# A change to a kernel

A Trainium2 kernel in raw Bass. Each change is traced through the code before it is run; then its result is given, and at the end why.

## The inputs

From the reference program:

~~~python
D_MODEL = 1024
BATCH = 1
SEQ = 1024
DEPTH = 1
ATTN_HEADS = 16
ATTN_KV_HEADS = 4
ATTN_HEAD_DIM = 64
ATTN_GROUPS = ATTN_HEADS // ATTN_KV_HEADS
ATTN_WIDTH = ATTN_HEADS * ATTN_HEAD_DIM
ATTN_KV_WIDTH = ATTN_KV_HEADS * ATTN_HEAD_DIM
WINDOW = 128
ATTN_BLOCK = 128
MLSTM_HEADS = 8
MLSTM_QK_DIM = 64
MLSTM_V_DIM = 128
MLSTM_QK_WIDTH = MLSTM_HEADS * MLSTM_QK_DIM
MLSTM_V_WIDTH = MLSTM_HEADS * MLSTM_V_DIM
MLSTM_CHUNK = 64
CONV_WIDTH = 4
FORGET_BIAS_LO = 3.0
FORGET_BIAS_HI = 6.0
M_INIT = -1e30
RMS_EPS = 1e-6
SPLIT_SIZES = (ATTN_WIDTH, ATTN_KV_WIDTH, ATTN_KV_WIDTH, ATTN_WIDTH,
               MLSTM_QK_WIDTH, MLSTM_QK_WIDTH, MLSTM_V_WIDTH, MLSTM_HEADS, MLSTM_HEADS,
               MLSTM_V_WIDTH, MLSTM_V_WIDTH, D_MODEL, D_MODEL)
SPLIT_IDX = tuple(sum(SPLIT_SIZES[:i + 1]) for i in range(len(SPLIT_SIZES) - 1))
PROJ_WIDTH = sum(SPLIT_SIZES)
F_GATE_OFFSET = sum(SPLIT_SIZES[:8])
kernel_name = 'hybrid_swa_sink_mlstm_gated_merge'
def setup_inputs(seed: int = 0) -> dict:
    key = jax.random.key(seed)
    ks = jax.random.split(key, 12)
    nrm = jax.random.normal
    x = nrm(ks[0], (BATCH, SEQ, D_MODEL), jnp.float32)
    norm_w = 1.0 + 0.02 * nrm(ks[1], (DEPTH, D_MODEL), jnp.float32)
    w_in = nrm(ks[2], (DEPTH, D_MODEL, PROJ_WIDTH), jnp.float32) * (D_MODEL ** -0.5)
    b_in = 0.01 * nrm(ks[3], (DEPTH, PROJ_WIDTH), jnp.float32)
    b_in = b_in.at[:, F_GATE_OFFSET:F_GATE_OFFSET + MLSTM_HEADS].add(
        jnp.linspace(FORGET_BIAS_LO, FORGET_BIAS_HI, MLSTM_HEADS, dtype=jnp.float32))
    attn_sinks = 0.5 * nrm(ks[4], (DEPTH, ATTN_HEADS), jnp.float32)
    conv_w = nrm(ks[5], (DEPTH, CONV_WIDTH, 2 * MLSTM_QK_WIDTH), jnp.float32) * (CONV_WIDTH ** -0.5)
    conv_b = 0.01 * nrm(ks[6], (DEPTH, 2 * MLSTM_QK_WIDTH), jnp.float32)
    mlstm_norm_w = 1.0 + 0.02 * nrm(ks[7], (DEPTH, MLSTM_V_WIDTH), jnp.float32)
    w_branch_attn = nrm(ks[8], (DEPTH, ATTN_WIDTH, D_MODEL), jnp.float32) * (ATTN_WIDTH ** -0.5)
    w_branch_mlstm = nrm(ks[9], (DEPTH, MLSTM_V_WIDTH, D_MODEL), jnp.float32) * (MLSTM_V_WIDTH ** -0.5)
    w_out = nrm(ks[10], (DEPTH, D_MODEL, D_MODEL), jnp.float32) * (D_MODEL ** -0.5)
    final_norm_w = 1.0 + 0.02 * nrm(ks[11], (D_MODEL,), jnp.float32)
    return {'x': x, 'norm_w': norm_w, 'w_in': w_in, 'b_in': b_in, 'attn_sinks': attn_sinks,
            'conv_w': conv_w, 'conv_b': conv_b, 'mlstm_norm_w': mlstm_norm_w,
            'w_branch_attn': w_branch_attn, 'w_branch_mlstm': w_branch_mlstm,
            'w_out': w_out, 'final_norm_w': final_norm_w}
def setup_inputs(seed=0):
    import zlib
    import numpy as np
    out = dict(_drawn_inputs(seed))
    spreads = {}
    factors = {'norm_w': 6.757,
     'attn_sinks': 200.0,
     'conv_b': 64.0,
     'mlstm_norm_w': 110.849,
     'final_norm_w': 22.621}
    for name, (base, spread) in spreads.items():
        noise = np.random.default_rng([zlib.crc32(name.encode()), seed]).standard_normal(out[name].shape)
        drawn = base * np.exp(spread * noise) if base else spread * noise
        out[name] = __import__('jax').numpy.asarray(drawn.astype(out[name].dtype))
    for name, factor in factors.items():
        out[name] = (out[name] * factor).astype(out[name].dtype)
    return out
~~~

## The kernel

This version passes the check below. Parts that the changes do not touch are left out, as marked.

~~~python
import concourse.bass as bass
from concourse import mybir
from contextlib import ExitStack
F32 = mybir.dt.float32
F32R = mybir.dt.float32r
BF16 = mybir.dt.bfloat16
I8 = mybir.dt.int8
ALU = mybir.AluOpType
ACT = mybir.ActivationFunctionType
AXX = mybir.AxisListType.X
ds = bass.ds
P = 128
D = 1024
T = 1024
KT = D // P
# ... lines 16 to 18 left out
MH, MK, MV = 8, 64, 128
PAIRS = MH // 2
EPS = 1e-6
NEG = -1e30
BANK = 512
KB = 1024
# ... lines 25 to 32 left out
KH = KT // 2
PRODUCT = KH * TERMS
PAIR = 7 * PRODUCT
WPAIRS = 32
BPAIRS = KT // 2
SPAIRS = WPAIRS + BPAIRS
# ... lines 39 to 58 left out
def final(i, count):
    return isinstance(i, int) and i == count - 1
# ... lines 61 to 64 left out
def chunk_at(pairs, c, half):
    each = (pairs * PAIR - PAIR - 24 - 56) // (2 * NB)
    return PAIR + 24 + each * 15 * (2 * c + half) // 16
def chunks_end(pairs):
    return PAIR + 24 + (pairs * PAIR - PAIR - 24 - 56) // (2 * NB) * 2 * NB
def build(nc, x, norm_w, w_in, b_in, sinks, conv_w, conv_b, mnorm_w, wba, wbm, w_out, fnorm_w, out):
    ctx = ExitStack()
# ... lines 72 to 77 stand in the diff
        EV_AT = W_AT + 34 * KB
        M_AT = EV_AT + 8 * KB
# ... lines 80 to 93 left out
        h22, s1, s4 = h_block("h22", 4), h_block("s1", 5), h_block("s4", 6)
# ... lines 95 to 105 left out
        BLOCKS = (h11, s2, h12, s3, h22, s1, s4)
# ... lines 107 to 113 left out
        w11 = at("w11", W_AT, [P, KH, P])
        w21 = at("w21", W_AT + 2 * KB, [P, KH, P])
        w12 = at("w12", W_AT + 4 * KB, [P, KH, P])
        w22 = at("w22", W_AT + 6 * KB, [P, KH, P])
        t1 = at("t1", W_AT + 8 * KB, [P, KH, P])
        t2 = at("t2", W_AT + 10 * KB, [P, KH, P])
        t4 = at("t4", W_AT + 12 * KB, [P, KH, P])
# ... lines 121 to 123 left out
        ring2, ring3, ring4 = ring(2, 14), ring(3, 18), ring(4, 22)
        ring0, ring1 = ring(0, 26), ring(1, 30)
# ... lines 126 to 135 left out
        ev = at("ev", EV_AT, [P, 2, T])
# ... lines 137 to 208 left out
        us_hi = sb("us_hi", [P, BANK], F32R)
        x_early = at("x_early", kept[0], [P, T])
        c_rows = [sb("c_rows0", [P, T]), at("c_rows1", M_AT + 16416, [P, T])]
        ps = ctx.enter_context(nc.psum_tensor("ps", [P, 8, BANK], F32))
# ... lines 213 to 215 left out
        UM_POOL = 3
# ... lines 217 to 219 left out
        scr_k = nc.dram_tensor("k_scratch", [KV, HD, T], F32).ap()
        scr_v = nc.dram_tensor("v_scratch", [KV, P, NB, HD], F32).ap()
        scr_c = nc.dram_tensor("c_scratch", [MH, T], F32).ap()
        scr_if = nc.dram_tensor("gates_scratch", [2, MH, T], F32).ap()
        scr_end = nc.dram_tensor("ends_scratch", [2, MH * NB, 1], F32).ap()
        scr_before = nc.dram_tensor("before_scratch", [MH, NB], F32).ap()
        scr_decay = nc.dram_tensor("decay_scratch", [MH * NB, 1], F32).ap()
# ... lines 227 to 233 stand in the diff
        scr_g = nc.dram_tensor("gm_scratch", [KT, P, T], F32).ap()
        params_in = sem("params_in")
# ... lines 236 to 253 left out
        s_hi = sem("s_hi")
# ... lines 255 to 266 left out
        w21_in = sem("w21_in")
        w12_in = sem("w12_in")
        w22_in = sem("w22_in")
        sum_made = sem("sum_made")
        w1_hi = sem("w1_hi")
        w2_hi = sem("w2_hi")
        w3_hi = sem("w3_hi")
        w4_hi = sem("w4_hi")
        w5_hi = sem("w5_hi")
        w6_hi = sem("w6_hi")
        w7_hi = sem("w7_hi")
        w1_ready = sem("w1_ready")
        w2_ready = sem("w2_ready")
        w3_ready = sem("w3_ready")
        w4_ready = sem("w4_ready")
        w5_ready = sem("w5_ready")
        w6_ready = sem("w6_ready")
        w7_ready = sem("w7_ready")
        p1_done = sem("p1_done")
        p2_done = sem("p2_done")
        p3_done = sem("p3_done")
        p4_done = sem("p4_done")
        p5_done = sem("p5_done")
        p6_done = sem("p6_done")
        p7_done = sem("p7_done")
        a_copied = sem("a_copied")
        b_out = sem("b_out")
        c_out = sem("c_out")
        c11_out = sem("c11_out")
        c12_out = sem("c12_out")
        c21_out = sem("c21_out")
        c22_out = sem("c22_out")
# ... lines 299 to 344 left out
        us_made = sem("us_made")
        us_out = sem("us_out")
        u_in = [sem(f"u_in{n}") for n in range(7)]
        u_hi = sem("u_hi")
        u_split = sem("u_split")
# ... lines 350 to 369 left out
        passed = sem("passed")
# ... lines 371 to 373 left out
        def token_half(h):
            return slice(h * BANK, (h + 1) * BANK)
# ... lines 376 to 381 left out
        def y_part(o, j, h, half=True):
# ... lines 383 to 389 left out
        def roots(o, tiles):
            first = 0 if o % 2 else 4
# ... lines 392 to 411 left out
        def product_bank(q, third):
            if third is None:
                return (BANK_A, BANK_B, BANK_C, BANK_D, BANK_A, BANK_B, BANK_C)[q]
            return THIRDS[(7 * third + q) % 3]
# ... lines 416 to 432 left out
        wba_cols = wba.rearrange("(k p) n -> p k n", p=P)
# ... lines 434 to 438 left out
        def _(sp):
# ... lines 440 to 510 left out
            def mlstm_weights(p):
# ... lines 512 to 519 left out
                sp.sem_inc(passed, 1)
                for j in range(2):
                    sp.dma_start(ev[:, j, :], scr_u[ds(p + KH * j, 1)].rearrange("a p n -> p (a n)")).then_inc(us_in, 16)
                pair_weights(i + 3, GM0 + 2 * P * p, GM0 + P + 2 * P * p)
                if not final(p, PAIRS):
                    pair_weights(i + 4, MQ0 + P + P * p, MK0 + P + P * p)
            ended(sp, PAIRS, mlstm_weights)
# ... lines 527 to 541 stand in the diff
                if n in (0, 2, 4):
                    half, rows = ((0, 0), None, (0, 1), None, (1, 1))[n]
                    src = scr_u[KH * rows:KH * rows + KH, :, token_half(half)]
                else:
# ... lines 546 to 559 stand in the diff
            def second_branch_weights(t):
                sp.dma_start(w_raw[slot(t)][:], wbm_cols[:, :, (t - BM) * P:(t - BM + 1) * P]).then_inc(w_in_sem[slot(t)], 16)
            def u_block(n):
                sp.dma_start(UM_f[:, n, 1], scr_m[2 * n:2 * n + 2].rearrange("a p n -> p a n")).then_inc(u_in[n], 16)
            sp.wait_ge(mu_out, 16 * PAIRS)
            sp.wait_ge(w3_ready, SPAIRS)
# ... lines 566 to 570 left out
            def weights(t0, tiles):
                cols = [c if isinstance(c, int) else sp.snap(c) for _, _, c in tiles]
                need = [n if isinstance(n, int) else sp.snap(n) for n in (t0 + j - 1 for j, _, _ in tiles)]
                for (j, src, _), c, n in zip(tiles, cols, need):
                    sp.wait_ge(w_split, n)
                    sp.sem_inc(passed, 1)
                    s = slot(BM + j)
                    sp.dma_start(w_raw[s][:], src[:, :, ds(c, P)]).then_inc(w_in_sem[s], 16)
            def output_weights(blocks):
                for half, dst in blocks:
                    first = BANK if dst in (f_o21, f_o22) else 0
                    sp.dma_start(dst[:], wo_rows[:, KH * half:KH * half + KH, first:first + BANK]).then_inc(wo_in, 16)
            sp.wait_ge(p4_done, SPAIRS)
            sp.wait_ge(p5_done, SPAIRS)
            sp.wait_ge(p3_done, SPAIRS)
# ... lines 586 to 632 left out
        def _(pool):
# ... lines 634 to 652 left out
            pool.sem_inc(consts_made, 1)
            def split(src, hi, lo):
                nc.gpsimd.tensor_tensor(hi, src, zero_col[:].to_broadcast(list(src.shape)), ALU.add)
                pool.drain()
                nc.gpsimd.tensor_tensor(lo, src, hi.bitcast(F32), ALU.subtract).then_inc(w_split, 1)
# ... lines 658 to 662 left out
            def add(dst, a, b, op=ALU.add):
                return nc.gpsimd.tensor_tensor(flat(dst), flat(a), flat(b), op)
            def low(raw_or_sum, ring_slot):
                hi, lo = ring_slot
                return nc.gpsimd.tensor_tensor(flat(lo[:]), flat(raw_or_sum[:]), flat(hi[:]).bitcast(F32), ALU.subtract)
            pool.wait_ge(first_w_hi, 1)
            for part, made in ((slice(0, KH), first_w_lo), (slice(KH, KT), w_split)):
                nc.gpsimd.tensor_tensor(flat(w_lo[0][:, part, :]), flat(w_raw[0][:, part, :]),
                                        flat(w_hi[0][:, part, :]).bitcast(F32), ALU.subtract).then_inc(made, 1)
            pool.wait_ge(w_in_sem[GATES], landed(GATES))
            split(gate_raw, w_hi[GATES][:, :, 0:P // 2], w_hi[GATES][:, :, P // 2:P])
            pool.wait_ge(x_norm, NB)
            split_tile(2, 2)
# ... lines 676 to 720 stand in the diff
                nc.gpsimd.tensor_tensor(a22, a21, a22, ALU.add)
                nc.gpsimd.tensor_tensor(a21, a11, a21, ALU.subtract)
                pool.drain()
                nc.gpsimd.tensor_tensor(a11, a22, a11, ALU.subtract)
                pool.drain()
                nc.gpsimd.tensor_tensor(a12, a12, a11, ALU.subtract).then_inc(us_made, 1)
            weights_of_pair(0)
            with pool.Fori(1, WPAIRS - 3) as i:
# ... lines 729 to 748 stand in the diff
            def split_tiles(i):
                for j in range(2):
# ... lines 751 to 763 left out
            o_sum(o_t1, 0, 1, 0, 0, 0, every).then_inc(sum_made, 1)
            pool.wait_ge(w1_hi, SPAIRS + 1)
            sub(o_ring[0][1][:], merged_part(0, 0, 0), o_ring[0][0][:].bitcast(F32)).then_inc(w1_ready, 1)
# ... lines 767 to 773 left out
            o_sum(o_t2, 1, 1, None, o_t1, 0, late).then_inc(sum_made, 1)
            o_sum(o_t3, 1, 1, 0, 1, 0, late).then_inc(sum_made, 1)
            pool.drain()
            o_sum(o_t4, 1, 0, None, o_t2, 0, late).then_inc(sum_made, 1)
            pool.wait_ge(w6_hi, SPAIRS + 1)
# ... lines 779 to 800 left out
        def _(pe):
# ... lines 802 to 909 left out
            def product_2(i, lo, hi, third):
# ... lines 911 to 914 left out
                if hi == PRODUCT:
                    mm.then_inc(p2_done, 1)
            def product_7(i, lo, hi, third):
                if lo == 0:
                    pe.wait_ge(w7_ready, i + 1)
                    if third is None:
                        until(pe, c_out, i)
                    else:
                        pe.wait_ge(a_copied, i + 1)
                mm = terms(product_bank(3, third), ring3, s3, lo, hi)
                if hi == PRODUCT:
                    mm.then_inc(p7_done, 1)
            def product_4(i, lo, hi, third):
                if lo == 0:
                    pe.wait_ge(w4_ready, i + 1)
                    pe.wait_ge(a_copied if third is None else b_out, i + 1)
                mm = terms(product_bank(4, third), ring0, h22, lo, hi)
                if hi == PRODUCT:
                    mm.then_inc(p4_done, 1)
            def product_5(i, lo, hi, third):
                if lo == 0:
                    pe.wait_ge(w5_ready, i + 1)
                    pe.wait_ge(b_out if third is None else c11_out, i + 1)
                mm = terms(product_bank(5, third), ring1, s1, lo, hi)
                if hi == PRODUCT:
                    mm.then_inc(p5_done, 1)
            def product_3(i, lo, hi, third):
                if lo == 0:
                    pe.wait_ge(w3_ready, i + 1)
                    pe.wait_ge(c11_out if third is None else c_out, i + 1)
                mm = terms(product_bank(6, third), ring4, s4, lo, hi)
# ... lines 946 to 959 stand in the diff
            pe.wait_ge(s_ready, 3)
            pairs(0, PRODUCT, 2 * PRODUCT)
            turn_attention_v(1)
            pairs(0, 2 * PRODUCT, 5 * PRODUCT)
            turn_gates()
            pairs(0, 5 * PRODUCT, 6 * PRODUCT)
            pe.wait_ge(s_ready, 4)
            pairs(0, 6 * PRODUCT, PAIR)
            def scores(n):
                for j in range(2):
                    for half in range(2):
                        first = n * P if n == 0 else (n - 1) * P + 64 * half
# ... lines 972 to 980 left out
            def attention_step(g):
                i0 = 1 + 3 * g
# ... lines 983 to 1047 left out
            def mlstm_step(p):
                i0 = 13 + 5 * p
# ... lines 1050 to 1117 left out
                more(count * PAIR)
            def turn_h(p):
                pe.wait_ge(m_h, p + 1)
                for j in range(2):
                    for c in range(NB):
                        mm = nc.tensor.transpose(ps[:, X[2 * j + c // 4], (c % 4) * P:(c % 4 + 1) * P],
# ... lines 1124 to 1132 stand in the diff
                    pairs(WPAIRS + 1, 3 * PRODUCT, PAIR)
                else:
                    pairs(WPAIRS + a, 0, PAIR)
            def branch(t, s, part, first=None, freed=False, highs=None):
                pe.wait_ge(w_split, t + 1)
                pe.wait_ge(tile_out, t - 1)
                for m in range(MMS):
# ... lines 1140 to 1160 left out
                    mm = nc.tensor.matmul(ps[:, 2 * s + b, :], w[:, k, :], part(k)[(0, 1, 0)[term]][:, token_half(b)],
# ... lines 1162 to 1164 left out
                mm.then_inc(tile_done, 1)
            def um_landed(k):
# ... lines 1167 to 1175 stand in the diff
                branch(BM + 2 * i, 1, um_part, None if later(i) else um_landed, highs=None if later(i) else um_high)
                if not later(i):
                    pe.wait_ge(c12_out, SPAIRS)
                branch(BM + 1 + 2 * i, 0, um_part, None, final(i, KT // 2))
            ended(pe, KT // 2, branch_m_step)
            def output_pair(o):
                i = SPAIRS + o
                bank_a, bank_b, bank_c, bank_d = O_BANKS[o % 2]
                def w2_rest():
                    pe.wait_ge(w2_ready, i + 2)
                pe.wait_ge(w1_ready, i + 1)
# ... lines 1187 to 1190 left out
                if o >= 2:
                    pe.wait_ge(c12_out, i - 1)
                terms(bank_a, o_ring[0], o11, 0, PRODUCT).then_inc(p1_done, 1)
                if o == 0:
                    pe.wait_ge(w2_ready, i + 1)
                    terms(bank_c, o_ring[2], o12, 0, PRODUCT, late=w2_rest).then_inc(p2_done, 1)
                pe.wait_ge(w6_ready, i + 1)
                terms(bank_b, o_ring[1], o_s2, 0, PRODUCT).then_inc(p6_done, 1)
                if o:
                    pe.wait_ge(w2_ready, i + 2)
                    terms(bank_c, o_ring[2], o12, 0, PRODUCT).then_inc(p2_done, 1)
                pe.wait_ge(w4_ready, i + 1)
                pe.wait_ge(a_copied, i + 1)
# ... lines 1204 to 1229 left out
        def _(act):
# ... lines 1231 to 1270 left out
            def high(ring_slot, raw_or_sum):
# ... lines 1272 to 1382 left out
            def attention_step(g):
                i0 = 1 + 3 * g
# ... lines 1385 to 1428 left out
                for n in range(NB + 3):
# ... lines 1430 to 1461 left out
                    if n == (7 if final(g, KV) else 9):
                        act.wait_ge(u_half, g + 1)
                        act.dma_start(scr_u[ds(2 * g, 2)].rearrange("a p n -> p a n")[:, :, token_half(0)],
                                      silu_z[:, :, token_half(0)]).then_inc(u_half_out, 16)
# ... lines 1466 to 1469 left out
                act.dma_start(scr_u[ds(2 * g, 2)].rearrange("a p n -> p a n")[:, :, token_half(1)],
                              silu_z[:, :, token_half(1)]).then_inc(u_out, 16)
# ... lines 1472 to 1480 left out
            def mlstm_step(p):
                i0 = 13 + 5 * p
                last = final(p, PAIRS)
# ... lines 1484 to 1491 stand in the diff
                            act.wait_ge(gm_out, 16 * p)
                        else:
                            act.wait_ge(ga_out, 16 * KV)
                    after(q, i0, ev_part(0, 0))
# ... lines 1496 to 1502 left out
                def after_o(q):
                    if q == 0:
                        act.wait_ge(m_conv, 2 * (p + 1))
                    after(q, i0 + 2, raw_part(0, 0))
                def after_gm(q):
                    if q == 0:
                        act.drain()
# ... lines 1510 to 1516 stand in the diff
                            block_high(n)
                def after_next(q):
# ... lines 1519 to 1521 left out
                    after(q, i0 + 4, raw_part(0, 0))
# ... lines 1523 to 1535 left out
                def tanh_z(m):
                    j, h = m % 2, m // 2
                    if m == 0:
                        act.drain()
                        act.wait_ge(c12_out, i0 + 2)
# ... lines 1541 to 1563 left out
                if later(p):
                    act.dma_start(scr_m[ds(2 * p - 2, 2)].rearrange("a p n -> p a n"), mz[:]).then_inc(mu_out, 16)
# ... lines 1566 to 1578 left out
                def sum_squares(c):
# ... lines 1580 to 1584 left out
                        ins = A(junk[:], v1[:, c, j, 0:MV], ACT.Square, scale=den_inv[:, c, j:j + 1],
                                accum_out=sumsq[:, 2 * c + j:2 * c + j + 1])
# ... lines 1587 to 1602 stand in the diff
                        m = c - 1
                        act.wait_ge(m_prod, 8 * p + c)
                        act.wait_ge(m_state, 8 * p + m)
                        for j in range(2):
                            ins = A(inter[:, j, :], inter_ps(slice(0, P), j), ACT.Copy, scale=tok_gate[:, m, 1, j:j + 1])
# ... lines 1608 to 1617 left out
                        load_c_rows(p + 1)
                    if c > 1:
# ... lines 1620 to 1625 stand in the diff
                sum_squares(NB - 1).then_inc(m_sumsq, 1)
                retire(chunks_end(count) + 20)
                if not last:
                    head_roots(p)
                retire(count * PAIR)
# ... lines 1631 to 1635 left out
            def store_gm(p):
                act.drain()
                act.wait_ge(c12_out, 13 + 5 * p + 4)
                act.dma_start(scr_g[ds(2 * p, 2)].rearrange("a p n -> p a n"), ev[:]).then_inc(gm_out, 16)
            def block_high(n):
                act.wait_ge(u_in[n], 16)
                A(BLOCKS[n][0][:], u_raw[n][:], ACT.Copy).then_inc(u_hi, 1)
            ended(act, PAIRS, mlstm_step)
            act.wait_ge(ga_out, 16 * KV)
            def gate_row(j, stored, k):
                act.dma_start(ev[:, j, :], stored[ds(k, 1)].rearrange("a p n -> p (a n)")).then_inc(gate_in[j], 16)
            def gate_tanh_of(j, n):
                act.wait_ge(gate_in[j], 16 * n)
                A(ev[:, j, :], ev[:, j, :], ACT.Tanh, scale=0.5).then_inc(gate_tanh, 1)
            def first_high(t):
                s = slot(t)
                act.wait_ge(w_in_sem[s], landed(t))
                A(w_hi[s][:], w_raw[s][:], ACT.Copy).then_inc(first_w_hi, 1)
            for a in range(BPAIRS):
                i, last = WPAIRS + a, a == BPAIRS - 1
                for q in range(7):
                    if q == 0 and a == 0:
                        act.wait_ge(m_prod, NB * PAIRS)
                    if q == 0 and a == 1:
                        act.wait_ge(mz_used, 6 * PAIRS)
# ... lines 1661 to 1672 stand in the diff
                            act.wait_ge(a_gated, 2 * a)
                        for j in range(2):
                            gate_row(j, scr_a, ROWS_OF[a][j])
                    if q == 1 and a == 2:
                        act.wait_ge(mu_ready, PAIRS)
                        act.dma_start(scr_m[KT - 2:KT].rearrange("a p n -> p a n"), mz[:]).then_inc(mu_out, 16)
                    if q == 4 and last:
                        act.wait_ge(w6_ready, SPAIRS)
                        act.wait_ge(w5_ready, SPAIRS)
                        first_high(BM)
                        for k in range(KT):
                            act.wait_ge(u_in[k // 2], 32)
                            A(um_part(k)[0], um_full(k), ACT.Copy).then_inc(u_hi, 1)
# ... lines 1686 to 1688 left out
                    if q == 6:
                        if last:
                            act.wait_ge(p3_done, SPAIRS)
# ... lines 1692 to 1694 left out
            def output_high(hi, f):
                A(hi[:], f[:], ACT.Copy).then_inc(wo_hi_ready, 1)
# ... lines 1697 to 1855 left out
        def _(dve):
# ... lines 1857 to 1981 left out
            def attention_step(g):
                i0 = 1 + 3 * g
# ... lines 1984 to 2057 left out
                for n in range(NB + 3):
# ... lines 2059 to 2079 left out
                    if n == (6 if final(g, KV) else 8):
# ... lines 2081 to 2084 left out
                        dve.sem_inc(u_half, 1)
# ... lines 2086 to 2092 left out
            def mlstm_step(p):
                i0 = 13 + 5 * p
# ... lines 2095 to 2105 left out
                def after_mz(q):
# ... lines 2107 to 2110 left out
                            dve.wait_ge(scores_done, NB * KV)
                    after(q, i0 + 1, (R_MZ + 2 * p, R_MZ + 2 * p + 1), mz_dest)
# ... lines 2113 to 2121 stand in the diff
                def retire(position):
                    for q in range(done[0], position // PRODUCT):
# ... lines 2124 to 2170 left out
                def branch_sums():
                    dve.wait_ge(us_in, 32 * (p + 1))
                    dve.sem_inc(passed, 1)
                    a11, a21, a12, a22 = [ev[:, j, token_half(h)] for j in range(2) for h in range(2)]
                    V.tensor_tensor(a22, a21, a22, ALU.add)
                    V.tensor_tensor(a21, a11, a21, ALU.subtract)
                    dve.drain()
# ... lines 2178 to 2187 stand in the diff
                    num = ps[:, X[2], 0:2 * (MV + 1)]
# ... lines 2189 to 2191 left out
                    if c < NB - 1:
                        first, second = [state_ps(slice(0, P), half) for half in range(2)]
# ... lines 2194 to 2211 left out
                for c in range(NB + 1):
# ... lines 2213 to 2215 left out
                    if c < NB:
# ... lines 2217 to 2223 left out
                                                  tok_gate[:, c, 2, j:j + 1], 0.5, ALU.mult, ALU.mult)
# ... lines 2225 to 2234 stand in the diff
                            silu_z_part(z_chunks.index(c))
                            dve.drain()
                        if c in (6, 7) and not last:
# ... lines 2238 to 2269 left out
            def block_low(n):
                dve.wait_ge(u_hi, n + 1)
                V.tensor_tensor(BLOCKS[n][1][:], u_raw[n][:], BLOCKS[n][0][:].bitcast(F32), ALU.subtract).then_inc(u_split, 1)
            ended(dve, PAIRS, mlstm_step)
            def gated_a(a, j):
                n = ROWS_OF[a][j]
                dve.wait_ge(gate_tanh, 2 * a + j + 1)
# ... lines 2277 to 2283 stand in the diff
                for q in range(7):
                    after(q, i, (None, None), a_part(a))
# ... lines 2286 to 2292 stand in the diff
                            normalised_h(PAIRS - 1)
                    elif q in (1, 2):
                        gated_a(a - 1, q - 1)
                    if a == 1 and q == 4:
                        gated_h(PAIRS - 1)
# ... lines 2298 to 2307 left out
            def first_low_2(part):
                V.tensor_tensor(o_ring[2][1][:, part, :], merged_part(1, 0, 0)[:, part, :],
                                o_ring[2][0][:, part, :].bitcast(F32), ALU.subtract).then_inc(w2_ready, 1)
            for n in range(KT):
                i, j = divmod(n, 2)
                last = n == KT - 1
                if n == 1:
                    dve.wait_ge(wo_in, 16 * 4)
                    V.tensor_tensor(f_s1[:], f_o21[:], f_o22[:], ALU.add).then_inc(wo_sum, 1)
                    V.tensor_tensor(f_s3[:], f_o11[:], f_o21[:], ALU.subtract).then_inc(wo_sum, 1)
# ... lines 2318 to 2495 left out
~~~

## The check

Each version is built for the chip and then run in the instruction-level simulator with its race detector on. The run must end, and the outputs must be finite and agree with the reference within bounds. A version can fail by a data race, a semaphore race, a deadlock, NaN or inf, wrong values, a read of memory that it has not written, or a refusal by the build. The simulator fills memory that was never written with NaN and refuses most reads of bytes that still belong to an earlier tile.

## Change 1, to the kernel above

~~~diff
--- before.py
+++ after.py
@@ -72,6 +72,7 @@
     with ctx:
         def sem(name):
             return ctx.enter_context(nc.semaphore(name))
+        US_FIRST, US_ALL = 48, 80
         BASE = 16512
         H_AT = BASE
         W_AT = H_AT + 112 * KB
@@ -227,7 +228,7 @@
         scr_u = nc.dram_tensor("u_scratch", [KT, P, T], F32).ap()
         scr_m = nc.dram_tensor("m_scratch", [KT, P, T], F32).ap()
         scr_us = nc.dram_tensor("u_sums_scratch", [2, 2, KH, P, BANK], F32).ap()
-        scr_uh = nc.dram_tensor("u_sum_high_scratch", [KH, P, BANK], F32).ap()
+        scr_uh = nc.dram_tensor("u_sum_high_scratch", [2, KH, P, BANK], F32).ap()
         scr_s = nc.dram_tensor("s_scratch", [2, P, KH, BANK], F32).ap()
         scr_split = nc.dram_tensor("s_split_scratch", [2, 2, P, KH, BANK], F32).ap()
         scr_a = nc.dram_tensor("ga_scratch", [KT, P, T], F32).ap()
@@ -527,15 +528,21 @@
             def branch_weights(a):
                 n, (n1, n2) = WPAIRS + a, ROWS_OF[a]
                 first, second = slice(n1 * P, (n1 + 1) * P), slice(n2 * P, (n2 + 1) * P)
+                def lower_left():
+                    sp.wait_ge(sum_made, 4 * n)
+                    sp.wait_ge(w2_ready, n)
+                    sp.dma_start(w21[:], wba_cols[:, KH:KT, first]).then_inc(w21_in, 16)
                 sp.wait_ge(w1_ready, n)
                 sp.dma_start(w11[:], wba_cols[:, 0:KH, first]).then_inc(w11_in, 16)
-                sp.wait_ge(w2_ready, n)
-                sp.dma_start(w21[:], wba_cols[:, KH:KT, first]).then_inc(w21_in, 16)
+                if a != 1:
+                    lower_left()
                 if a == 0:
                     sp.wait_ge(p1_done, WPAIRS)
                     tokens_block(0)
                 sp.wait_ge(w7_ready, n)
                 sp.dma_start(w12[:], wba_cols[:, 0:KH, second]).then_inc(w12_in, 16)
+                if a == 1:
+                    lower_left()
                 sp.wait_ge(w3_ready, n)
                 sp.dma_start(w22[:], wba_cols[:, KH:KT, second]).then_inc(w22_in, 16)
             def tokens_block(n):
@@ -546,14 +553,16 @@
                     j, h = {1: (0, 0), 3: (0, 1), 5: (1, 1), 6: (1, 0)}[n]
                     src = scr_us[j, h]
                 into = u_raw[n][:]
-                if n == 6:
-                    sp.dma_start(s4[0][:].bitcast(F32), scr_uh.rearrange("k p n -> p k n")).then_inc(u_in[n], 16)
-                    into = s4[1][:].bitcast(F32)
+                if n >= 5:
+                    high, into = BLOCKS[n][0][:].bitcast(F32), BLOCKS[n][1][:].bitcast(F32)
+                    sp.dma_start(high, scr_uh[6 - n].rearrange("k p n -> p k n")).then_inc(u_in[n], 16)
                 sp.dma_start(into, src.rearrange("k p n -> p k n")).then_inc(u_in[n], 16)
             branch_weights(0)
-            sp.wait_ge(us_out, 32 * PAIRS)
+            sp.wait_ge(us_out, US_ALL * (PAIRS - 1) + US_FIRST)
             for n, done in ((1, p6_done), (2, p2_done), (3, p7_done), (4, p4_done), (5, p5_done), (6, p3_done)):
                 sp.wait_ge(done, WPAIRS)
+                if n == 5:
+                    sp.wait_ge(us_out, US_ALL * PAIRS)
                 tokens_block(n)
             for a in range(1, BPAIRS):
                 branch_weights(a)
@@ -676,45 +685,84 @@
             pool.wait_ge(tile_done, 2)
             split_tile(3, 1)
             split_tile(4, 0)
-            def sums(i, hook=None):
+            def first_sum(i):
                 pool.drain()
                 pool.wait_ge(w11_in, 16 * i + 16)
                 pool.wait_ge(w12_in, 16 * i + 16)
                 add(t1[:], w12[:], w11[:], ALU.subtract).then_inc(sum_made, 1)
                 pool.drain()
+            def second_sum(i):
                 pool.wait_ge(w22_in, 16 * i + 16)
                 add(t2[:], w22[:], t1[:], ALU.subtract).then_inc(sum_made, 1)
+            def third_sum():
                 add(w12[:], w22[:], w12[:], ALU.subtract).then_inc(sum_made, 1)
+            def fourth_sum(i):
+                pool.wait_ge(w21_in, 16 * i + 16)
+                add(t4[:], w21[:], t2[:], ALU.subtract).then_inc(sum_made, 1)
+            def low_1(i):
+                pool.wait_ge(w1_hi, i + 1)
+                low(w11, ring0).then_inc(w1_ready, 1)
+            def low_2(i):
+                pool.wait_ge(w2_hi, i + 1)
+                low(w21, ring2).then_inc(w2_ready, 1)
+            def low_3(i):
+                pool.wait_ge(w3_hi, i + 1)
+                low(w22, ring4).then_inc(w3_ready, 1)
+            def low_4(i):
+                pool.wait_ge(w4_hi, i + 1)
+                low(t4, ring0).then_inc(w4_ready, 1)
+            def low_5(i):
+                pool.wait_ge(w5_hi, i + 1)
+                low(t1, ring1).then_inc(w5_ready, 1)
+            def low_6(i):
+                pool.wait_ge(w6_hi, i + 1)
+                low(t2, ring1).then_inc(w6_ready, 1)
+            def low_7(i):
+                pool.wait_ge(w7_hi, i + 1)
+                low(w12, ring3).then_inc(w7_ready, 1)
+            def sums(i, hook=None):
+                first_sum(i)
+                second_sum(i)
+                third_sum()
                 if hook is not None:
                     hook()
                 if later(i):
-                    pool.wait_ge(w1_hi, i + 1)
-                    low(w11, ring0).then_inc(w1_ready, 1)
-                pool.wait_ge(w6_hi, i + 1)
-                low(t2, ring1).then_inc(w6_ready, 1)
-                pool.wait_ge(w21_in, 16 * i + 16)
-                add(t4[:], w21[:], t2[:], ALU.subtract).then_inc(sum_made, 1)
+                    low_1(i)
+                low_6(i)
+                fourth_sum(i)
             pool.wait_ge(w1_hi, 1)
             low(w11, ring0).then_inc(w1_ready, 1)
             pool.wait_ge(tile_done, 4)
             sums(0)
-            def weights_of_pair(i, new_tokens=False, hook=None):
-                pool.wait_ge(w2_hi, i + 1)
-                low(w21, ring2).then_inc(w2_ready, 1)
-                pool.wait_ge(w7_hi, i + 1)
-                low(w12, ring3).then_inc(w7_ready, 1)
-                if not new_tokens:
-                    pool.wait_ge(w3_hi, i + 1)
-                    low(w22, ring4).then_inc(w3_ready, 1)
-                pool.wait_ge(w4_hi, i + 1)
-                low(t4, ring0).then_inc(w4_ready, 1)
-                if new_tokens:
-                    pool.wait_ge(w3_hi, i + 1)
-                    low(w22, ring4).then_inc(w3_ready, 1)
-                pool.wait_ge(w5_hi, i + 1)
-                low(t1, ring1).then_inc(w5_ready, 1)
-                if not final(i, SPAIRS):
-                    sums(i + 1, hook)
+            def lows_of_pair(i):
+                low_2(i)
+                low_7(i)
+                low_3(i)
+                low_4(i)
+                low_5(i)
+            def weights_of_pair(i, hook=None):
+                lows_of_pair(i)
+                sums(i + 1, hook)
+            def first_branch_pair(i):
+                first_sum(i)
+                second_sum(i)
+                third_sum()
+                low_1(i)
+                low_6(i)
+                low_2(i)
+                low_7(i)
+                fourth_sum(i)
+                low_4(i)
+                low_5(i)
+                low_3(i)
+            def branch_pair(i):
+                first_sum(i)
+                low_1(i)
+                second_sum(i)
+                low_6(i)
+                third_sum()
+                fourth_sum(i)
+                lows_of_pair(i)
             def last_branch_sums():
                 pool.wait_ge(us_in, 32 * PAIRS)
                 a11, a21, a12, a22 = [ev[:, j, token_half(h)] for j in range(2) for h in range(2)]
@@ -729,20 +777,20 @@
                 weights_of_pair(i)
             weights_of_pair(WPAIRS - 3, hook=last_branch_sums)
             weights_of_pair(WPAIRS - 2)
-            weights_of_pair(WPAIRS - 1)
-            weights_of_pair(WPAIRS, new_tokens=True)
+            lows_of_pair(WPAIRS - 1)
+            first_branch_pair(WPAIRS)
             for i in range(WPAIRS + 1, SPAIRS):
-                weights_of_pair(i)
+                branch_pair(i)
             for j in range(2):
                 s = slot(BM + j)
                 if j == 0:
                     pool.wait_ge(p2_done, SPAIRS)
                 if j == 1:
-                    pool.wait_ge(u_hi, 6 + UM_POOL + 1)
-                    pool.wait_ge(u_split, 6 + 2)
+                    pool.wait_ge(u_hi, 5 + UM_POOL + 1)
+                    pool.wait_ge(u_split, 5 + 2)
                     nc.gpsimd.tensor_tensor(um_part(UM_POOL)[1], um_full(UM_POOL), um_part(UM_POOL)[0].bitcast(F32),
                                             ALU.subtract).then_inc(um_3_ready, 1)
-                    pool.wait_ge(u_split, 6 + KT - 1)
+                    pool.wait_ge(u_split, 5 + KT - 1)
                 pool.wait_ge(first_w_hi, j + 2)
                 nc.gpsimd.tensor_tensor(flat(w_lo[s][:]), flat(w_raw[s][:]), flat(w_hi[s][:]).bitcast(F32), ALU.subtract)\
                     .then_inc(w_split, 1)
@@ -946,14 +994,9 @@
                 if hi == PRODUCT:
                     mm.then_inc(p3_done, 1)
             ORDER = (product_1, product_6, product_2, product_7, product_4, product_5, product_3)
-            def pairs(i0, lo, hi, thirds=False, blocks=None):
+            def pairs(i0, lo, hi, thirds=False):
                 for q in range(lo // PRODUCT, (hi + PRODUCT - 1) // PRODUCT):
                     a, b = max(lo - q * PRODUCT, 0), min(hi - q * PRODUCT, PRODUCT)
-                    if blocks is not None:
-                        if q < 6:
-                            pe.wait_ge(blocks, q + 1)
-                        else:
-                            pe.wait_ge(u_in[q], 32)
                     if a < b:
                         ORDER[q % 7](i0 + q // 7, a, b, q // 7 if thirds else None)
             pairs(0, 0, PRODUCT)
@@ -1124,9 +1167,48 @@
                                                  v1[:, c, j, 0:MV], ident[:])
                 mm.then_inc(m_h_turned, 1)
             ended(pe, PAIRS, mlstm_step)
+            def first_branch_pair(i):
+                def part(bank, weights, tokens, first=False, last=False):
+                    for k in range(KH):
+                        mm = nc.tensor.matmul(ps[:, bank, :], weights[:, k, :], tokens[:, k, :], start=first and k == 0,
+                                              stop=last and k == KH - 1)
+                    return mm
+                def in_parts(n, ring_slot, w_low):
+                    hi, lo = BLOCKS[n]
+                    if n < 5:
+                        pe.wait_ge(u_hi, n + 1)
+                    else:
+                        pe.wait_ge(u_in[n], 32)
+                    part(product_bank(n, None), ring_slot[0], hi, first=True)
+                    pe.wait_ge(w_low, i + 1)
+                    part(product_bank(n, None), ring_slot[1], hi)
+                    if n < 5:
+                        pe.wait_ge(u_split, n + 1)
+                    return part(product_bank(n, None), ring_slot[0], lo, last=True)
+                pe.wait_ge(w1_hi, i + 1)
+                pe.wait_ge(c21_out, i)
+                in_parts(0, ring0, w1_ready).then_inc(p1_done, 1)
+                pe.wait_ge(w6_hi, i + 1)
+                pe.wait_ge(c22_out, i)
+                in_parts(1, ring1, w6_ready).then_inc(p6_done, 1)
+                pe.wait_ge(w2_hi, i + 1)
+                pe.wait_ge(c12_out, i)
+                in_parts(2, ring2, w2_ready).then_inc(p2_done, 1)
+                pe.wait_ge(w7_hi, i + 1)
+                pe.wait_ge(c_out, i)
+                in_parts(3, ring3, w7_ready).then_inc(p7_done, 1)
+                pe.wait_ge(w4_hi, i + 1)
+                pe.wait_ge(a_copied, i + 1)
+                in_parts(4, ring0, w4_ready).then_inc(p4_done, 1)
+                pe.wait_ge(w5_hi, i + 1)
+                pe.wait_ge(b_out, i + 1)
+                in_parts(5, ring1, w5_ready).then_inc(p5_done, 1)
+                pe.wait_ge(w3_hi, i + 1)
+                pe.wait_ge(c11_out, i + 1)
+                in_parts(6, ring4, w3_ready).then_inc(p3_done, 1)
             for a in range(BPAIRS):
                 if a == 0:
-                    pairs(WPAIRS, 0, PAIR, blocks=u_split)
+                    first_branch_pair(WPAIRS)
                 elif a == 1:
                     pairs(WPAIRS + 1, 0, 3 * PRODUCT)
                     turn_h(PAIRS - 1)
@@ -1167,9 +1249,9 @@
                 if k == UM_POOL:
                     pe.wait_ge(um_3_ready, 1)
                 else:
-                    pe.wait_ge(u_split, 6 + (k + 1 if k < UM_POOL else k))
+                    pe.wait_ge(u_split, 5 + (k + 1 if k < UM_POOL else k))
             def um_high(k):
-                pe.wait_ge(u_hi, 6 + k + 1)
+                pe.wait_ge(u_hi, 5 + k + 1)
             def branch_m_step(i):
                 if not later(i):
                     pe.wait_ge(c22_out, SPAIRS)
@@ -1484,8 +1566,33 @@
                 count = 4 if last else 5
                 z_chunks = (3, 4, 5, 7) if last else (2, 3, 4, 5)
                 done = [0]
-                us_chunk = 4 if last else 3
-                us_store = 6 if last else 4
+                split_4, store_4, split_1, store_1 = ((4, 1), (5, 1), (7, 0), (8, 0)) if last else \
+                    ((1, 1), (2, 1), (3, 1), (4, 1))
+                def branch_step(step):
+                    if step == split_4:
+                        act.wait_ge(us_made, 3 * p + 1)
+                        act.sem_inc(passed, 1)
+                        A(us_hi[:], ev[:, 1, token_half(0)], ACT.Copy).then_inc(s_hi, 1)
+                    if step == store_4:
+                        act.drain()
+                        act.wait_ge(us_made, 3 * p + 2)
+                        act.dma_start(scr_us[:, 0, ds(p, 1)].rearrange("j a p n -> p j (a n)"), ev[:, :, token_half(0)])\
+                            .then_inc(us_out, 16)
+                        act.dma_start(scr_us[0, 1, ds(p, 1)].rearrange("a p n -> p (a n)"), ev[:, 0, token_half(1)])\
+                            .then_inc(us_out, 16)
+                        act.dma_start(scr_uh[0, ds(p, 1)].rearrange("a p n -> p (a n)"), us_hi[:].bitcast(F32))\
+                            .then_inc(us_out, 16)
+                    if step == split_1:
+                        act.wait_ge(us_out, US_ALL * p + US_FIRST)
+                        act.sem_inc(passed, 1)
+                        A(us_hi[:], ev[:, 1, token_half(1)], ACT.Copy).then_inc(s_hi, 1)
+                    if step == store_1:
+                        act.drain()
+                        act.wait_ge(us_made, 3 * p + 3)
+                        act.dma_start(scr_us[1, 1, ds(p, 1)].rearrange("a p n -> p (a n)"), ev[:, 1, token_half(1)])\
+                            .then_inc(us_out, 16)
+                        act.dma_start(scr_uh[1, ds(p, 1)].rearrange("a p n -> p (a n)"), us_hi[:].bitcast(F32))\
+                            .then_inc(us_out, 16)
                 def after_v(q):
                     if q == 0:
                         if later(p):
@@ -1510,7 +1617,6 @@
                         act.wait_ge(c12_out, i0 + 3)
                         for j in range(2):
                             A(raw[:, j, 3:], raw[:, j, 3:], ACT.Tanh, scale=0.5).then_inc(o_tanh, 1)
-                        act.wait_ge(us_out, 32 * (p + 1))
                     after(q, i0 + 3, ev_part(0, 0))
                     if last:
                         for n in {1: (0,), 4: (1,), 5: (2, 3), 6: (4,)}.get(q, ()):
@@ -1587,16 +1693,7 @@
                     return ins
                 for c in range(NB + 1):
                     retire(chunk_at(count, c, 0))
-                    if c == us_chunk:
-                        act.wait_ge(us_made, 2 * p + 1)
-                        act.sem_inc(passed, 1)
-                        A(us_hi[:], ev[:, 1, token_half(0)], ACT.Copy).then_inc(s_hi, 1)
-                    if c == us_store:
-                        act.drain()
-                        act.wait_ge(us_made, 2 * p + 2)
-                        act.dma_start(scr_uh[ds(p, 1)].rearrange("a p n -> p (a n)"), us_hi[:].bitcast(F32)).then_inc(us_out, 16)
-                        act.dma_start(scr_us[:, :, ds(p, 1)].rearrange("j h a p n -> p (j h) (a n)"),
-                                      ev[:].rearrange("p j (h n) -> p (j h) n", h=2)).then_inc(us_out, 16)
+                    branch_step((c, 0))
                     if c == 0:
                         place_v(1)
                     if c > 1:
@@ -1620,6 +1717,7 @@
                         sum_squares(c - 2)
                     if c < NB:
                         retire(chunk_at(count, c, 1))
+                        branch_step((c, 1))
                         if c in z_chunks:
                             tanh_z(z_chunks.index(c))
                 retire(chunks_end(count))
@@ -1661,12 +1759,10 @@
                     if q == 0 and a == 3:
                         act.wait_ge(m_h_turned, PAIRS)
                     after(q, i, a_part(a)(0, 0), last)
-                    if a == 0 and q == 0:
-                        block_high(5)
                     if a == 0 and q == 2:
                         store_gm(PAIRS - 1)
                         head_roots(PAIRS - 1)
-                    if q == 3 and not last:
+                    if q == (3 if a else 5) and not last:
                         if a == 0:
                             act.wait_ge(gm_out, 16 * PAIRS)
                         else:
@@ -2113,9 +2209,11 @@
                 def after_o(q):
                     after(q, i0 + 2, (R_O + 2 * p, R_O + 2 * p + 1), raw_part)
                 def after_gm(q):
+                    if q == 3:
+                        dve.wait_ge(us_out, US_ALL * (p + 1))
                     after(q, i0 + 3, (R_GM + 2 * p, R_GM + 2 * p + 1), ev_part)
                     if last:
-                        for n in {2: (0,), 5: (1,), 6: (2, 3)}.get(q, ()):
+                        for n in {2: (0,), 4: (1,), 6: (2, 3)}.get(q, ()):
                             block_low(n)
                 def after_next(q):
                     after(q, i0 + 4, (R_MQ + 1 + p, R_MK + 1 + p), raw_part)
@@ -2178,10 +2276,10 @@
                     V.tensor_tensor(a11, a22, a11, ALU.subtract)
                     dve.drain()
                     V.tensor_tensor(a12, a12, a11, ALU.subtract).then_inc(us_made, 1)
-                def branch_sum_low():
-                    dve.wait_ge(s_hi, 4 + p + 1)
+                def branch_sum_low(half):
+                    dve.wait_ge(s_hi, 4 + 2 * p + half + 1)
                     dve.sem_inc(passed, 1)
-                    part = ev[:, 1, token_half(0)]
+                    part = ev[:, 1, token_half(half)]
                     V.tensor_tensor(part.bitcast(F32R), part, us_hi[:].bitcast(F32), ALU.subtract).then_inc(us_made, 1)
                 def advance(c):
                     dve.wait_ge(m_prod, 8 * p + c + 1)
@@ -2225,10 +2323,12 @@
                         ins.then_inc(m_sT, 1)
                     if c:
                         denominators(c - 1)
-                    if c == 2 and not last:
+                    if c == 1 and not last:
                         branch_sums()
-                    if c == (5 if last else 3):
-                        branch_sum_low()
+                    if c == (5 if last else 2):
+                        branch_sum_low(0)
+                    if c == (8 if last else 4):
+                        branch_sum_low(1)
                     if c < NB:
                         retire(chunk_at(count, c, 1))
                         if c in z_chunks:
@@ -2277,7 +2377,7 @@
                 V.scalar_tensor_tensor(merged[:, n, :], ev[:, j, :], 1.0, merged[:, n, :], ALU.add, ALU.mult)\
                     .then_inc(a_gated, 1)
             def second_low(k):
-                dve.wait_ge(u_hi, 6 + k + 1)
+                dve.wait_ge(u_hi, 5 + k + 1)
                 V.tensor_tensor(um_part(k)[1], um_full(k), um_part(k)[0].bitcast(F32), ALU.subtract).then_inc(u_split, 1)
             for a in range(BPAIRS):
                 i, last = WPAIRS + a, a == BPAIRS - 1
@@ -2286,7 +2386,6 @@
                     if a == 0:
                         if q == 1:
                             block_low(4)
-                            block_low(5)
                         if q in (4, 5):
                             gated_z(PAIRS - 1, q - 4)
                         if q == 6:
~~~

### Trace

1. The diff, in order.
- `US_FIRST, US_ALL = 48, 80` are new constants. `scr_uh` grows to `[2, KH, P, BANK]` (DRAM).
- SP `branch_weights`: the `w21` load also waits `sum_made`, and for a=1 moves behind `w12`. Token block 5 now loads as high and low, like 6. The `us_out` waits become 288 and 320.
- Pool: `sums` and `weights_of_pair` are cut into pieces, with new orders for pair 32 and pairs 33 to 35. The `u_hi` and `u_split` bases go from 6 to 5.
- PE: `first_branch_pair` replaces `blocks=u_split`, on banks A to D, waiting on the highs.
- ACT: `branch_step` stores the sums in two groups. The `us_out` wait in `after_gm` goes, `block_high(5)` goes, and the a=0 gate loads move from q=3 to q=5.
- DVE: waits `us_out` at gm q=3. `block_low(1)` comes earlier, `block_low(5)` goes, `branch_sum_low` takes a half, and `branch_sums` moves to c=1.

2. `us_out` counts. `store_4` issues three DMAs (48) and `store_1` two (32), 80 in all. ACT's `split_1` waits `US_ALL * p + US_FIRST`, and ACT issues the other 32 only after it. Can increments of pair p+1 mix with those of pair p? DVE waits `US_ALL * (p + 1)` at gm q=3, then makes `us_made` 3(p+1)+2, on which the next `store_4` waits. So each first group starts from exactly 80p. SP's 288 is 3*80+48 and can only mean the last first group; 320 is the total. The shared-semaphore warning in the Trainium skill's DMA page is met, since every threshold is the full sum of what can be in flight.

3. `us_made` and `s_hi`. p=0: `branch_sums` gives 1, low(0) gives 2, low(1) gives 3. The ACT waits are 1, 2, 3. p=3: Pool's hook gives 10, DVE 11 and 12; ACT waits 10, 11, 12. `s_hi`: low(half) waits 4+2p+half+1, so 5 and 6 for p=0, 11 and 12 for p=3, and ACT adds two a pair. Counts agree.

4. `us_hi` is one buffer used twice. `split_1` overwrites it after 80p+48, so its store has landed, and after DVE's low(0), because `store_4` waited `us_made` 3p+2. The next `split_4` needs the `scr_uh[1]` store landed. For p+1 < 3, DVE's us_out wait precedes its `branch_sums`. For p=3 the sum is Pool's, but `store_gm` has ACT wait `c12_out` of the gm pair, which DVE signals after its q=3 wait. Closed.

5. Placement. With `PRODUCT`=12 (the range formula and 7-product pair agree with TERMS of 3) and count 5, `chunk_at` is 108+15(2c+half). At c=4, half 1 it is 243, which retires entries 0 to 19; gm begins at entry 21, at c=5, half 1. `store_1` at (4,1) is before that. DVE reaches gm q=3 (entry 24) at c=6, half 1. For p=3, count 4: c=8 gives 258, entries 0 to 20, so `store_1` at (8,0) also precedes gm. No wait sits in front of its own producer on ACT.

6. Cycle between ACT and DVE? ACT (1,1) waits `branch_sums`, at DVE c=1 before its half-1 retire. That needs `us_in` from SP, which stands behind weight loads in left-out lines. As far as their pattern shows, those need the lows of the next pair, whose highs need entries up to 6, retired by both engines at position 108. Low(0) at DVE c=2 needs (1,1); `store_4` (2,1) needs low(0); `split_1` (3,1) needs only DMA; low(1) at c=4 needs it; `store_1` (4,1) needs low(1). For p=3: (4,1), c=5, (5,1), (7,0), c=8, (8,0). Acyclic.

7. `ev` reuse without ACT's old wait. The late group reads only `ev[:, 1, token_half(1)]`. ACT's gm destination is `ev_part(0, 0)`, in the first group, whose landing ACT saw at `split_1`. DVE's first use of part (1,1) must be at q=3 or later; the `after` body is left out. The intermediate at q=1 (bank B, `b_out`) has two other parts available, both in the first group, and uses ACT's copy of product 1, hence follows it. No conflict is shown by the printed lines.

8. Block 5. `scr_us[1,1]` holds a22's low part, written by `branch_sum_low(1)` as F32R before `store_1`; `scr_uh[6 - n]` gives index 1 for n=5 and 0 for n=6, as stored. SP waits 320 before n=5, and `p5_done` frees s1 in both parts. `u_in[5]` reaches 32. Shapes are `[P, KH, BANK]` on both sides, with no DMA cast. `u_hi` and `u_split` now count five blocks; Pool's 5+3+1=9 equals five blocks plus um 0 to 3. PE and DVE bases moved alike.

9. PE `first_branch_pair`. Each product gets 12 matmuls: start on the first k of high times high, stop on the last of high times low. The intermediate parts use start=False, so they accumulate in one group; `first_mm` appears once per product. Banks are protected by `c21_out`, `c22_out`, `c12_out`, `c_out`, then `a_copied`, `b_out`, `c11_out`. Each ring slot is read after its hi wait, its low after `_ready`. Block n≤4 waits `u_hi` n+1 and `u_split` n+1. DVE's `block_low(4)` at a=0 q=1 needs only p6 of this pair, issued before product 4. Acyclic.

10. Raw weights. Could `w21` be replaced before `fourth_sum` reads it, now after low_2? `lower_left` waits `sum_made` 4n: 132 at n=33 is the fourth sum of pair 32. `w22` is last read by low_3, in every order after sums 2 and 3; `w12` by low_7; `w11`, from pair 1 on, by low_1 after `first_sum`. t1 and t2 are rewritten by Pool after low_5 and low_6, and `first_sum` begins with a drain. `fourth_sum` reads t2 after low_6, which had waited for ACT's read of it. Sum order 1 to 4 is unchanged, so ACT's thresholds keep their meaning.

11. Does `branch_pair` close a cycle? It waits `w1_hi` before `second_sum`, and `w6_hi` before `third_sum`. If ACT made the w7 high of pair 33 before its w1 high, ACT would wait on sum 3 while Pool waited on `w1_hi`. ACT's order inside `after` is left out. Ring 0 is free for w1 after product 4, ring 3 for w7 already after product 7, so either order is possible. Pool's low order everywhere begins 1, 6, 2, 7, and w1 then w6 first is consistent with the new interleave. It stays open.

12. The gate loads at a=0 q=5 still wait `gm_out` 64 and come after `store_gm(PAIRS - 1)` at q=2; later is harmless to `ev`, and their readers wait `gate_in`. The tail `lows_of_pair(31)`, `first_branch_pair(32)`, then `branch_pair` 33 to 35 covers each low and sum once per pair.

13. Weighing. No printed line shows a fault: counts, landing of stores and reuse of `us_hi` close. The remaining risk is a cycle through `branch_pair` (step 11), then the part DVE writes at gm q=1. The riskiest new access is ACT's early gm write to `ev_part(0, 0)`, closed by `act.wait_ge(us_out, US_ALL * p + US_FIRST)`. The forecast is a pass.

Verdict before the run: it passes the check (chance of passing: 69 in 100).

### Result

The version deadlocked.

~~~text
DeadlockException: Deadlock detected!
simulate(): machine quiescent with 8 timeline(s) still parked — deadlock:
  Core 0: DVE waits for ACT, ACT waits for DVE.
  The program has branches, so an instruction said to be still to come may never run.
  Core 0: DVE is stuck at I-10677 (TensorTensor, kernel.py:2301): m_inter (Sem202) is 27 and must be >= 28. ACT I-8372 (Activation, kernel.py:1704) would add 1, but comes 4 instructions after I-8367, where ACT is stuck.
  Core 0: ACT is stuck at I-8367 (DMACopy, kernel.py:1592): us_made (Sem219) is 11 and must be >= 12. DVE I-10686 (TensorTensor, kernel.py:2283) would add 1, but comes 8 instructions after I-10677, where DVE is stuck.
  Core 0: PE is stuck at I-5310 (EventSemaphore, just before kernel.py:941): w4_ready (Sem155) is 31 and must be >= 32. PL I-1073 (TensorTensor, kernel.py:676) would add 1, but PL is stuck at it; 8 more instructions would add to it.
  Core 0: PL is stuck at I-1073 (TensorTensor, kernel.py:676): w4_hi (Sem148) is 31 and must be >= 32. ACT I-8386 (Activation, kernel.py:1354) would add 1, but comes 14 instructions after I-8367, where ACT is stuck; 8 more instructions would add to it.
  Core 0: SP is stuck at I-763 (DMACopy, kernel.py:559): p4_done (Sem162) is 31 and must be >= 32. PE I-5322 (Matmult, kernel.py:941) would add 1, but comes 12 instructions after I-5310, where PE is stuck; 8 more instructions would add to it.
~~~

## Trying a fix

DVE waits for `m_inter` 28 with 27 reached, and ACT waits for `us_made` 12 with 11 reached. ACT adds to `m_inter` for each c above 1, seven times a pair, so 28 is the add of c=8 in pair 3. Change 1 placed `store_1` at (8, 0), and `branch_step((c, 0))` stands before that add. The twelfth `us_made` comes from `branch_sum_low(1)`, which the line with `8 if last` runs at c=8 only after `advance(7)`, likely the waiter for 28. Each engine thus waits in front of its own next add. PE, Pool and SP follow through `w4_hi`, `w4_ready` and `p4_done`. A repair must put the low part ahead of `advance(7)`. At c=7 its input `s_hi` 12 already exists, from `split_1` at (7, 0). The other placements leave the store after ACT's add of that chunk.

~~~diff
--- before.py
+++ after.py
@@ -2328,5 +2328,5 @@
                     if c == (5 if last else 2):
                         branch_sum_low(0)
-                    if c == (8 if last else 4):
+                    if c == (7 if last else 4):
                         branch_sum_low(1)
                     if c < NB:
~~~

At c=7 DVE follows `advance(6)`, for which ACT's add 27 comes after `split_1` at (7, 0), so `s_hi` is never awaited in a circle. ACT then finds `us_made` 12 at (8, 0). Counts and bytes stay: the earlier store does not read the second half of row 1 of `ev`. What weighs against a pass is code this run never reached: ACT's order of highs against `branch_pair`, and, in the last pair, DVE's early intermediate writes to `ev`. Chance of passing: 75 in 100.

The patched version passed the check.

The run confirms the cure for the last pair and lets the `branch_pair` order, guessed from left-out lines, complete; the patched version was not run on a chip. "A repair must put the low part ahead of `advance(7)`" is false: moving `store_1` behind ACT's c=8 inter copy, still before the gm pair, would also break the circle. Nothing of the change is given up; only DVE's subtraction comes one step earlier.

## Why change 1 failed

The rule, from code and message: an in-order engine must not wait for a result whose producer stands behind something that the same engine has still to issue. Before the change the last pair's low part was made at c=5 and awaited at the top of step 6. By the Trainium skill's PSUM page, ScalarE and VectorE queues are strict FIFO, so a chip would hang too (not run).

The trace in hindsight. Step 6 went wrong. It listed "(7,0), c=8, (8,0)" and closed with "Acyclic", without placing either side against the chunk work of the same step. Step 5's "No wait sits in front of its own producer on ACT" missed that the wait stood in front of ACT work on which the DVE producer depends. Step 13 rested on both and placed the remaining risk elsewhere.

The print shows `branch_step((c, 0))` ahead of the inter copy for `m = c - 1`, and `denominators(c - 1)` ahead of `branch_sum_low(1)`. Part of the body of `advance` is left out; that it holds the wait for `m_inter` 28 is inferred, while the message itself shows that wait ahead of DVE's add to `us_made`. The other low parts are stored at (2,1), (4,1) and (5,1), after ACT's inter copy of that step. Only `(8, 0)` shares a step with its low part while standing at its top.

Step 11's open question about `branch_pair` was not the fault: the patched version keeps those lines and completed.

To carry over. When a handshake between two in-order engines is moved into a shared loop, write both engines' instruction order for each step where both sides meet, the last pair included. Check that the producer needs nothing that the waiting engine issues after its wait.
